# A change to a kernel

A Trainium2 kernel in raw Bass. Each change is traced through the code before it is run; then its result is given, and at the end why.

## The inputs

From the reference program:

~~~python
D_MODEL = 1024
BATCH = 1
SEQ = 512
DEPTH = 1
PLE_DIM = 256
HEAD_DIM = 64
A_Q_HEADS = 8
A_KV_HEADS = 2
A_GROUP = A_Q_HEADS // A_KV_HEADS
A_WINDOW = 128
B_HEADS = 8
B_PATTERNS = ((128, 1), (512, 4), (2048, 16))
N_HEADS_TOTAL = A_Q_HEADS + B_HEADS
A_Q = A_Q_HEADS * HEAD_DIM
A_KV = A_KV_HEADS * HEAD_DIM
B_W = B_HEADS * HEAD_DIM
D_IN = A_Q + 2 * A_KV + 3 * B_W
D_MIX = A_Q + B_W
D_FF = 2816
NUM_BUCKETS = 32
MAX_DISTANCE = 2048
BLOCK = 128
EPS = 1e-6
NEG_INF = -1e30
DEPTH_2 = 2
CTX_LEN = 256
GRID_W = 64
FOURIER_WIDTH = D_MODEL // 4
N_FOURIER_HEADS = 4
FOURIER_HEAD_DIM = FOURIER_WIDTH // N_FOURIER_HEADS
V_HEAD_DIM = 64
QK_NOPE_DIM = 64
QK_ROPE_DIM = 32
QK_HEAD_DIM = QK_NOPE_DIM + QK_ROPE_DIM
N_MLA_HEADS = (D_MODEL - FOURIER_WIDTH) // V_HEAD_DIM
MLA_WIDTH = N_MLA_HEADS * V_HEAD_DIM
Q_LORA_RANK = 384
KV_LORA_RANK = 128
MIX_WIDTH = FOURIER_WIDTH + MLA_WIDTH
IN_PROJ_WIDTH = FOURIER_WIDTH + Q_LORA_RANK + KV_LORA_RANK + QK_ROPE_DIM
def setup_inputs(seed=0):
    out = dict(first_inputs(seed))
    for name, value in second_inputs(seed + 1).items():
        if name != "x":
            out[name + "_2"] = value
    return out
def setup_inputs(seed=0):
    import zlib
    import numpy as np
    out = dict(_drawn_inputs(seed))
    spreads = {}
    factors = {'sinks': 8.0,
     'ffn2_pre_g': 2.878,
     'ffn2_post_g': 4.119,
     'ple_pre_g': 5.462,
     'ctx_2': 7.904,
     'c_ctx_2': 2.847,
     'b_ada_2': 3.662,
     'g_mix_2': 8.0,
     'b_fourier_2': 8.0,
     'g_q_a_2': 8.0,
     'w_q_b_2': 3.04,
     'g_kv_a_2': 8.0,
     'g_ffn_2': 8.0,
     'b_dw_2': 8.0,
     'g_final_2': 2.829}
    for name, (base, spread) in spreads.items():
        noise = np.random.default_rng([zlib.crc32(name.encode()), seed]).standard_normal(out[name].shape)
        drawn = base * np.exp(spread * noise) if base else spread * noise
        out[name] = __import__('jax').numpy.asarray(drawn.astype(out[name].dtype))
    for name, factor in factors.items():
        out[name] = (out[name] * factor).astype(out[name].dtype)
    return out
~~~

## The kernel

This version passes the check below. Parts that the changes do not touch are left out, as marked.

~~~python
from contextlib import ExitStack
import math
import numpy as np
import concourse.bass as bass
from concourse import mybir
F32 = mybir.dt.float32
F32R = mybir.dt.float32r
ALU = mybir.AluOpType
ACT = mybir.ActivationFunctionType
AX_X = mybir.AxisListType.X
P = 128
D = 1024
KD = D // P
TL, TC = 512, 256
# ... lines 15 to 25 left out
MLA_H, NOPE, ROPE = 12, 64, 32
MLA_SCALE = (NOPE + ROPE) ** -0.5
NMOD = 48
# ... lines 29 to 65 left out
class Cols:
    def __init__(self):
        self.at, self.n = {}, 0
    def add(self, name, tiles):
        self.at[name] = self.n
        self.n += tiles
# ... lines 72 to 80 left out
class Role:
    def __init__(self, sem, primed=0):
        self.sem, self.n, self.primed = sem, primed, primed
# ... lines 84 to 87 left out
class Span:
    def __init__(self, sem, base):
        self.sem, self.base = sem, base
    def on(self, k):
        v = self.base + k + 1
        return self.sem, max(v, 0) if isinstance(v, int) else v
# ... lines 94 to 103 left out
def build(nc, d):
    ctx = ExitStack()
    with ctx:
# ... lines 107 to 109 left out
        def sb(name, shape, dt=F32, at=None):
            size = int(np.prod(shape[1:])) * 4
            if at is None:
                at = place["next"]
                place["next"] += (size + 31) // 32 * 32
                assert place["next"] <= top, name
            return nc.alloc_sbuf_tensor_at(name, shape, dt, offset=at)
        KB = 1024
# ... lines 118 to 120 left out
        mod = sb("mod", [P, 2, NMOD, 2])
        gains = sb("gains", [P, 2, 2, 2, KD])
# ... lines 123 to 130 left out
        cx = sb("cx", [P, KD, TC])
# ... lines 132 to 136 left out
        XN = place["next"]
        xnh = sb("xnh", [P, KD, TL], F32R)
        xnl = sb("xnl", [P, KD, TL], F32R)
        HM = place["next"]
        hmh = sb("hmh", [P, KF, TL], F32R)
        hml = sb("hml", [P, KF, TL], F32R)
        SH = place["next"]
# ... lines 144 to 152 left out
        rstd = sb("rstd", [P, TL], at=SH)
        tmp = sb("tmp", [P, 2, TL], at=SH + 2 * KB)
        nt = dict(sq=sb("nt_sq", [P, 4, TL], at=HM + 60 * KB), rstd=rstd, tmp=tmp)
        nt_r2 = dict(nt, rstd=r2)
        fsb = sb("fsb", [P, 4, TL], at=XN)
        pn_ffn = dict(sq=sb("pf_sq", [P, 4, TL], at=XN + 8 * KB), rstd=rstd, tmp=tmp)
        pn_hm = dict(sq=sb("ph_sq", [P, 4, TL], at=HM + 48 * KB), rstd=rstd, tmp=tmp)
        f_hm = sb("f_hm", [P, KD, TL], at=HM + 72 * KB)
# ... lines 161 to 169 left out
        kh = sb("kh", [P, 10, TL], F32R, at=HM + 32 * KB)
        kl = sb("kl", [P, 10, TL], F32R, at=HM + 52 * KB)
        vh = sb("vh", [P, 4, 6 * 192], F32R, at=HM + 72 * KB)
        vl = sb("vl", [P, 4, 6 * 192], F32R, at=HM + 90 * KB)
        vt1 = sb("vt1", [P, TL], at=AR)
        sp = [sb(f"sp{i}", [P, 1280], at=at) for i, at in enumerate((AR, HM + 108 * KB))]
# ... lines 176 to 181 stand in the diff
        q2 = sb("q2", [96, MLA_H, TL], at=HM)
        k2 = sb("k2", [96, MLA_H, TL + TC], at=HM + 24 * KB)
        v2 = sb("v2", [P, 6, MLA_H * HD], at=HM + 60 * KB)
        qst2 = sb("qst2", [96, 2, TL], at=HM + 78 * KB)
        p2 = sb("p2", [P, 2, TL + TC], at=HM + 82 * KB)
        pt2 = sb("pt2", [P, 2, TL + TC], at=SH)
# ... lines 188 to 201 left out
        ps = ctx.enter_context(nc.psum_tensor("ps", [P, 8, TL], F32))
# ... lines 203 to 211 left out
        s_block2 = sem("block2_loads")
# ... lines 213 to 234 left out
        def col(name, n=0):
            return cols[:, bass.ds(COLS.at[name] + n, 1)]
# ... lines 237 to 255 left out
        def ring_act(e, base, n, evac=lambda j, i: None):
            def step(j, i):
                e.wait_ge(*used.on(base + BODY * i + j))
                evac(j, i)
                split_hi(e, base + j + HL, i)
            units(e, n, BODY, step)
        def ring_dve(e, base, n, evac=lambda j, i: None):
# ... lines 263 to 278 left out
        def dense(e, out, w, acts, T, kb=KD, wait_k=None):
# ... lines 280 to 295 left out
        class Setup:
            LOADS = 6
            def __init__(self):
                self.const = r["const"].span(4)
                self.negs = r["negs"].span(1)
                self.silu = r["silu_c"].span(1)
                self.first = None
                self.mm, self.relx = r["tab_mm"].span(1), r["relx"].span(1)
                self.tsb = r["tab_sb"].span(1)
# ... lines 305 to 346 left out
            def pe(self, e):
                e.wait_ge(*self.const.on(3))
# ... lines 349 to 357 left out
            def dve(self, e):
                self.wait(e)
                for s in range(RAW):
                    for n in range(4 * s, 4 * s + 4):
                        self.first.dve_scaled(e, n)
                    split_lo(e, s)
            def dve_rest(self, e):
                for s in range(RAW, HL):
                    split_lo(e, s)
                e.tensor_scalar(negs[:], negs[:], -1.0, None, ALU.mult).then_inc(self.negs.sem, 1)
        class Norm:
            def __init__(self, srcs, ready, T, dim, t, gain=None, shift=None, outs=None, plain=None, bank=4, order=None):
# ... lines 370 to 381 left out
            def act_squares(self, e, first=0, last=None):
                for n in range(first, self.n if last is None else last):
                    self.ready(e, n)
                    if n >= 4:
                        e.wait_ge(*self.ss.on(n - 4))
                    e.activation(self.t["sq"][:, n % 4, 0:self.T], self.srcs[n], ACT.Square).then_inc(self.sq.sem, 1)
            def pe_stats(self, e, first=0, last=None):
                for n in range(first, self.n if last is None else last):
                    e.wait_ge(*self.sq.on(n))
                    e.matmul(ps[:, self.bank, 0:self.T], ones[:], self.t["sq"][:, n % 4, 0:self.T], start=n == 0,
                             stop=n == self.n - 1, skip_group_check=True).then_inc(self.ss.sem, 1)
            def act_std(self, e, half=False):
                e.wait_ge(*self.ss.on(self.n - 1))
                f = 4.0 if half else 1.0
                e.activation(self.t["rstd"][:, 0:self.T], ps[:, self.bank, 0:self.T], ACT.Sqrt,
                             scale=f / self.dim, bias=eps[:, int(half):int(half) + 1]).then_inc(self.std.sem, 1)
            def dve_rstd(self, e):
                e.wait_ge(*self.std.on(0))
                e.reciprocal(self.t["rstd"][:, 0:self.T], self.t["rstd"][:, 0:self.T]).then_inc(self.rs.sem, 1)
            def act_scaled(self, e, first=0, last=None):
                for at in range(first, self.n if last is None else last):
                    n = self.order[at]
                    self.ready(e, n)
                    e.activation(self.outs[0][:, n, :], self.srcs[n], ACT.Copy, scale=self.gain(n)).then_inc(self.hi.sem, 1)
                    if at >= 4:
                        e.wait_ge(*self.ss.on(at - 4))
                    e.activation(self.t["sq"][:, at % 4, :], self.srcs[n], ACT.Square).then_inc(self.sq.sem, 1)
            def dve_scaled(self, e, at):
                n = self.order[at]
                e.wait_ge(*self.hi.on(at))
# ... lines 412 to 438 stand in the diff
                    e.scalar_tensor_tensor(out=self.plain[:, n, 0:self.T], in0=self.srcs[n], scalar=self.gain(n),
                                           in1=self.t["rstd"][:, 0:self.T], op0=ALU.mult,
                                           op1=ALU.mult).then_inc(self.out.sem, 1)
        class Modulation:
            def __init__(self, l):
                self.l, self.first = l, take("ada", NMOD)
                self.prod, self.prod_d = r["prod"].span(NMOD), r["prod_d"].span(NMOD)
                self.acc = r["mod_acc"].span(2 * NMOD)
                self.mod, self.gain = r["mod"].span(1), r["gain"].span(4)
            def pool(self, e):
                e.wait_ge(*setup.silu.on(0))
                def tile(j, i):
                    a = 2 * i + j
                    e.wait_ge(ada_full[j], 16 * (self.first // 2 + 1) + 16 * i)
                    e.wait_ge(*self.acc.on(2 * a - 2))
                    e.tensor_tensor(prod[:], ada[:, j, :], silu_c[:, 0, :], ALU.mult).then_inc(self.prod.sem, 1)
                units(e, NMOD, 2, tile)
            def dve(self, e, a, slot):
                e.wait_ge(*self.prod.on(a))
                e.tensor_tensor(ada[:, slot, :], ada[:, slot, :], silu_c[:, 1, :], ALU.mult).then_inc(self.prod_d.sem, 1)
            def act(self, e, a, slot):
                for v, (done, p_) in enumerate(((self.prod, prod[:]), (self.prod_d, ada[:, slot, :]))):
                    e.wait_ge(*done.on(a))
                    e.activation(p_, p_, ACT.Copy, accum_out=mod[:, self.l, bass.ds(a, 1), v]).then_inc(self.acc.sem, 1)
            def finish(self, e):
                e.wait_ge(*self.acc.on(2 * NMOD - 1))
                l, c = self.l, COLS.at[f"b_ada{self.l}"]
                e.tensor_tensor(mod[:, l], mod[:, l], cols[:, c:c + NMOD].unsqueeze(2).broadcast_to([P, NMOD, 2]),
                                ALU.add).then_inc(self.mod.sem, 1)
                e.wait_ge(*self.mod.on(0))
                for st in range(2):
                    for w, (g0, g) in enumerate(((8, "g_mix"), (32, "g_ffn"))):
                        c = COLS.at[f"{g}{l}"]
                        e.scalar_tensor_tensor(out=gains[:, l, st, w, :], in0=mod[:, l, g0:g0 + KD, st], scalar=1.0,
                                               in1=cols[:, c:c + KD], op0=ALU.add, op1=ALU.mult) \
                            .then_inc(self.gain.sem, 1)
        class Tiles:
            def __init__(self, units_):
                self.units = units_
            def on(self, n):
# ... lines 479 to 492 stand in the diff
                if host is not None:
                    self.host, host.guest = host, self.norm
            def act(self, e):
                if self is first_pre:
                    setup.act_rest(e)
                    self.norm.act_std(e)
                    return setup.act_conditioning(e)
                if self.late:
                    self.norm.act_scaled(e)
# ... lines 502 to 508 stand in the diff
            def pe(self, e):
                if self is first_pre:
                    setup.pe_rest(e)
                if self.late:
# ... lines 513 to 515 left out
                if not self.tiles:
                    e.wait_ge(*self.host.out.on(KD - 1))
            def dve(self, e):
                if self is first_pre:
                    setup.dve_rest(e)
                if self.stats:
                    self.norm.dve_rstd(e)
                if self.tiles and not self.late:
# ... lines 524 to 532 stand in the diff
                self.out = Tiles([(on_dve, order.index(n)) for n in range(KD)])
            def act(self, e):
                self.norm.act_squares(e, self.early)
                self.norm.act_std(e, self.half)
            def add(self, e, n):
                at = self.order.index(n)
                e.wait_ge(*self.upd.on(at))
                e.tensor_tensor(x[:, n, :], x[:, n, :], self.norm.t["tmp"][:, at % 2, :], ALU.add) \
                    .then_inc(self.out.units[n][0].sem, 1)
# ... lines 542 to 560 stand in the diff
        class GateUp:
            def __init__(self, T, pre, conv=None, mods=None):
                self.T, self.pre, self.xn, self.conv, self.mods = T, pre, pre.out, conv, mods
                if pre.late:
# ... lines 565 to 571 left out
            def pe(self, e):
# ... lines 573 to 584 left out
                if self.pre.late:
                    def first(j, i):
# ... lines 587 to 632 left out
            def dve(self, e):
                T = self.T
                def make_h(m, q, val):
                    e.wait_ge(*self.sil.on(m))
                    e.wait_ge(*self.h_lo.on(m - 2))
                    if self.conv is None:
                        e.tensor_tensor(hbuf[:, q, 0:T], sil[:, 0:T], val, ALU.mult).then_inc(self.h.sem, 1)
                    else:
                        e.scalar_tensor_tensor(out=hbuf[:, q, 0:T], in0=val, scalar=col(f"b_dw{self.conv}", m + KF),
                                               in1=sil[:, 0:T], op0=ALU.add, op1=ALU.mult).then_inc(self.h.sem, 1)
                def lo(m, q):
                    e.wait_ge(*self.h_hi.on(m))
                    dst = (slice(None), bass.ds(m, 1), slice(0, T))
                    e.tensor_tensor(hml[dst].rearrange("p a t -> p (a t)"), hbuf[:, q, 0:T],
                                    hmh[dst].rearrange("p a t -> p (a t)").bitcast(F32),
                                    ALU.subtract).then_inc(self.h_lo.sem, 1)
                def conv(j, m, q):
# ... lines 650 to 652 left out
                    for k, (o, s, w) in enumerate(((slice(1, T), slice(0, T - 1), f"w_dw0{l}"),
# ... lines 654 to 656 left out
                        e.scalar_tensor_tensor(out=y[:, q, o], in0=ps[:, j, s], scalar=col(w, m + off), in1=y[:, q, o],
                                               op0=ALU.mult, op1=ALU.add).then_inc(dn.sem, 1)
                def step(j, i):
# ... lines 660 to 663 left out
                    if j % 2 == 1:
                        if self.conv is None:
                            e.tensor_tensor(up[:], ps[:, j, :], r2[:], ALU.mult).then_inc(self.us.sem, 1)
# ... lines 667 to 676 left out
                    else:
                        if self.conv is None:
                            e.wait_ge(*self.sil.on(m - 1))
                            e.tensor_tensor(gate[:], ps[:, j, :], r2[:], ALU.mult).then_inc(self.gs.sem, 1)
# ... lines 681 to 683 left out
                if self.pre.late:
                    e.wait_ge(*self.pre.norm.rs.on(0))
                units(e, 2 * KF, BODY, step)
        class Down:
            guest = None
            SH = KF // 2
            def __init__(self, T, gu, stream=None, gate=None, x_role=None):
# ... lines 691 to 705 left out
            def bank(self, n):
# ... lines 707 to 751 left out
            def update(self, e, hf):
                xs, T = self.stream
# ... lines 754 to 773 left out
        class Ffn:
            def __init__(self, l, pre_gain, post_gain, ready, post, order=tuple(range(KD))):
# ... lines 776 to 783 left out
                srcs = [fsb[:, n, :] if n < 4 else ps[:, n - 4, :] for n in range(KD)]
                self.post = down.post = PostNorm(srcs, f_ready, pn_ffn, lambda n: col(post_gain, n), True, 4, order)
            def pe(self, e):
                self.pre.pe(e)
                self.gu.pe(e)
                self.down.pe(e)
                self.post.pe(e)
            def act(self, e):
                self.pre.act(e)
                self.gu.act(e)
                self.down.act(e)
                self.post.act(e)
            def dve(self, e):
                self.pre.dve(e)
                self.gu.dve(e)
                self.down.dve(e)
                self.post.dve(e)
            def pool(self, e):
                self.gu.pool(e)
        class Attention:
            def __init__(self, heads, tt, tiles, q, k, v, qst, p, pt, mix, dk, scale, ready, q0=0, kslot=None,
# ... lines 805 to 933 left out
            def act(self, e):
                n = self.heads * self.tt
                for u in range(n + 2):
                    if u >= 2:
                        self.copy_rest(e, u - 2)
                    if u < n:
                        self.exponents(e, u)
        class MixTurn:
            def __init__(self, mix, n, tt, outs, ready):
                self.mix, self.n, self.tt = mix, n, tt
                self.outs, self.ready = outs, ready
                self.mm, self.hi, self.out = r["mt_mm"].span(n), r["mt_hi"].span(n), r["mt"].span(n)
# ... lines 946 to 953 left out
            def act(self, e):
                T = self.tt * P
                for c in range(self.n):
                    e.wait_ge(*self.mm.on(c))
                    e.activation(self.outs[0][:, c, 0:T], ps[:, c % 4, 0:T], ACT.Copy).then_inc(self.hi.sem, 1)
            def dve(self, e):
                T = self.tt * P
                for c in range(self.n):
                    e.wait_ge(*self.hi.on(c))
                    e.tensor_tensor(self.outs[1][:, c, 0:T], ps[:, c % 4, 0:T],
                                    self.outs[0][:, c, 0:T].bitcast(F32), ALU.subtract).then_inc(self.out.sem, 1)
        class Mixer1:
            EARLY, N, H, STEPS = 5, len(IN1), 16, 18
            BANKS = ((7,), (5,), (2,), (7,), (5,), (2,), (5,), (7,), (2, 5), (2, 5), (7, 5), (7, 5), (7,), (5,), (7,), (7,),
# ... lines 968 to 971 left out
            def __init__(self, xn):
# ... lines 973 to 998 left out
            def order(self, h):
# ... lines 1000 to 1004 left out
            def keys(self, h, qt):
                first = max(qt - 1, 0) if h < 8 else 0
                return first, (qt + 1 - first) * P
            def s_ap(self, h, qt):
                _, n = self.keys(h, qt)
                bank, at = (qt // 2, 256 * (qt % 2)) if h < 8 else ((1, 384), (2, 0), (1, 0), (0, 0))[qt]
# ... lines 1011 to 1014 left out
            def st(self, what, h, qt):
# ... lines 1016 to 1047 left out
            def scores(self, e, h):
# ... lines 1049 to 1055 left out
                for u, qt, bank_done in self.order(h):
                    if h > 0:
                        e.wait_ge(*self.cmb.on(bank_done - 4))
                    first, n = self.keys(h, qt)
# ... lines 1060 to 1064 left out
            def turn(self, e, h):
# ... lines 1066 to 1073 left out
                for b, width in enumerate(self.PT_GROUPS[b_head]):
                    if h > 0 and b < len(self.PT_GROUPS[int(h - 1 >= 8)]):
                        e.wait_ge(*self.lo.on(self.group(h - 1, b)))
                    for kt in range(4):
                        if not lo_col <= at[kt] < lo_col + width:
                            continue
                        for qt in range(kt, 4 if b_head else min(kt + 2, 4)):
                            first, _ = self.keys(h, qt)
# ... lines 1082 to 1086 left out
            def values(self, e, h):
                b_head, side = int(h >= 8), h % 2
# ... lines 1089 to 1126 left out
            def act_in(self, e, s):
                kind, j = IN1[s]
                e.wait_ge(*used.on(self.base + s))
                bank = self.BANKS[s][0]
# ... lines 1131 to 1197 left out
            def dve_in(self, e, s):
                kind, j = IN1[s]
                e.wait_ge(*used.on(self.base + s))
                bank, hi0 = self.BANKS[s][0], self.hi0[s]
# ... lines 1202 to 1208 left out
                elif kind == "k":
                    for side in range(2):
                        a = slice(HD * side, HD * side + HD)
                        e.wait_ge(*self.in_hi.on(hi0 + 2 * side + 1))
                        for half in range(2):
                            e.scalar_tensor_tensor(out=kl[HD * half:HD * half + HD, 2 * j + side, :], in0=ps[a, bank, :],
                                                   scalar=col("b_in", 8 + j)[a], in1=kh[a, 2 * j + side, :].bitcast(F32),
                                                   op0=ALU.add, op1=ALU.subtract).then_inc(self.in_lo.sem, 1)
# ... lines 1217 to 1224 left out
            def combine(self, e, h):
# ... lines 1226 to 1228 left out
                for u, qt, bank_done in self.order(h):
                    first, n = self.keys(h, qt)
                    at, g0 = self.p_at(h, qt), (3 - qt + first) * P
                    e.wait_ge(*self.S.on(bank_done))
                    e.tensor_tensor_reduce(out=sp[h % 2][:, at:at + n], in0=self.s_ap(h, qt), in1=strip[h % 2][:, g0:g0 + n],
                                           scale=-0.125, scalar=negs[:, h:h + 1], op0=ALU.add, op1=ALU.min,
                                           accum_out=self.st(0, h, qt)).then_inc(self.cmb.sem, 1)
# ... lines 1236 to 1238 left out
            def turned_lo(self, e, h):
                lo_col = 0
                for b, width in enumerate(self.PT_GROUPS[int(h >= 8)]):
                    e.wait_ge(*self.hi.on(self.group(h, b)))
                    e.tensor_tensor(self.pt(h, 1, lo_col, width), ps[:, 3 + b, 0:width],
                                    self.pt(h, 0, lo_col, width).bitcast(F32), ALU.subtract) \
                        .then_inc(self.lo.sem, 1)
# ... lines 1246 to 1271 left out
            def pool(self, e):
# ... lines 1273 to 1281 left out
                for h in range(self.H):
                    e.wait_ge(*self.rinv.on(h))
                    for qt in range(4):
                        _, n = self.keys(h, qt)
                        p_ = sp[h % 2][:, self.p_at(h, qt):self.p_at(h, qt) + n]
                        e.tensor_scalar(p_, p_, stat[:, 2, h % 2, qt:qt + 1], None, ALU.mult).then_inc(self.scl.sem, 1)
                    if h + 2 < 8:
                        self.sink_columns(e, h + 2)
        class OutProj:
            guest = post = None
            def __init__(self, T, acts, ready, stream=None, gate=None, x_role=None):
                self.T, self.acts, self.ready, self.stream, self.gate = T, acts, ready, stream, gate
                self.base = take("slabs", KD)
                self.out = r["ev_a"].span(KD) if gate is None else r[x_role].span(KD)
# ... lines 1296 to 1327 left out
            def dve(self, e):
                if self.gate is None:
                    return ring_dve(e, self.base, KD)
                xs, T = self.stream
                def evac(j, i):
                    n = BODY * i + j
                    xa = xs[:, bass.ds(n, 1), 0:T].rearrange("p a t -> p (a t)")
                    e.scalar_tensor_tensor(out=xa, in0=ps[:, j, 0:T], scalar=self.gate(n), in1=xa, op0=ALU.mult,
                                           op1=ALU.add).then_inc(self.out.sem, 1)
                ring_dve(e, self.base, KD, evac)
                if self.guest is not None:
# ... lines 1339 to 1345 stand in the diff
                self.sg, self.y = r["sg"].span(KD), r["y"].span(KD)
                self.p_hi, self.p_lo = r["p_hi"].span(1), r["p_lo"].span(1)
            def pe(self, e):
                for n in range(KD):
# ... lines 1350 to 1352 left out
                    if n == 0:
                        dense_and_sums(e, ps[:, 0, :], slab(self.base), self.pre).then_inc(used.sem, 1)
# ... lines 1355 to 1360 stand in the diff
                    for n in range(4):
                        e.wait_ge(*self.gs.on(4 + n))
# ... lines 1363 to 1368 left out
            def act(self, e):
                e.wait_ge(*self.mods.gain.on(3))
                for dst, src in ((cx, d["ctxT"]), (rope, d["rope"])):
                    e.dma_start(dst[:], src).then_inc(s_block2, 16)
                e.dma_start(p_raw[:], d["pT"]).then_inc(s_pload, 16)
                for n in range(KD):
                    e.wait_ge(*self.gs.on(n))
                    e.activation(sg[:, n, :], sg[:, n, :], ACT.Sigmoid).then_inc(self.sg.sem, 1)
                    split_hi(e, self.base + n + HL)
# ... lines 1378 to 1384 stand in the diff
                    e.wait_ge(*used.on(self.base + n))
                    e.tensor_tensor(sg[:, n, :], ps[:, n % 4, :], r2[:], ALU.mult).then_inc(self.gs.sem, 1)
                    split_lo(e, self.base + n + HL)
# ... lines 1388 to 1394 stand in the diff
                        else:
# ... lines 1396 to 1405 stand in the diff
                self.first = 0 if full else 5
                self.fin_hi, self.fin = r["fin_hi"].span(self.tt if full else 0), r["fin"].span(self.tt if full else 0)
# ... lines 1408 to 1410 left out
            def cq_ready(self, e, c):
                e.wait_ge(*self.cq.on(c if self.full else 0))
            def pe(self, e):
                T, acts = self.T, (xnh, xnl)
                by_k = lambda kb: e.wait_ge(*self.xn.on(kb))
                for k in range(self.first, 7):
                    s = self.base + k - self.first
                    e.wait_ge(*lo_done.on(s))
                    w = slab(s)
                    if k < 2:
# ... lines 1421 to 1427 left out
                    else:
                        if self.full:
# ... lines 1430 to 1437 stand in the diff
                    if k == 1:
                        for t in range(self.tt):
                            e.activation(finh[:, t, :], ps[:, t, 0:256], ACT.Copy).then_inc(self.fin_hi.sem, 1)
# ... lines 1441 to 1446 stand in the diff
                    s = self.base + k - self.first
                    e.wait_ge(*used.on(s))
                    if k == 1:
                        for t in range(self.tt):
                            e.wait_ge(*self.fin_hi.on(t))
# ... lines 1452 to 1457 stand in the diff
                    rotary_add(e, out, 0, T, self.rot, 0, self.kr)
                else:
# ... lines 1460 to 1464 left out
        def rotary(e, out, bank, slot, T, rot):
            e.tensor_tensor(rt2[64:96, slot, 0:T], ps[96:128, bank, 0:T], rope[96:128, 0:T], ALU.mult).then_inc(rot.sem, 1)
            e.tensor_tensor(out, ps[64:96, bank, 0:T], rope[64:96, 0:T], ALU.mult).then_inc(rot.sem, 1)
        def rotary_add(e, out, slot, T, rot, n, done):
            e.wait_ge(*rot.on(n + 1))
            e.tensor_tensor(out, out, rt2[64:96, slot, 0:T], ALU.add).then_inc(done.sem, 1)
        class Fourier:
            def __init__(self, l, T, inp, nq, nkv):
# ... lines 1473 to 1478 left out
            def pe(self, e):
                T, tt = self.T, self.tt
                e.wait_ge(*self.inp.fin.on(tt - 1))
                e.wait_ge(*self.inp.kr.on(0))
# ... lines 1483 to 1554 left out
        class NormOnly:
            def __init__(self, norm):
                self.norm = norm
            def act(self, e):
                self.norm.act_squares(e)
                self.norm.act_std(e)
                self.norm.act_hi(e)
            def pe(self, e):
                self.norm.pe_stats(e)
            def dve(self, e):
                self.norm.dve_rstd(e)
                self.norm.dve_tiles(e)
        class QProj:
            def __init__(self, T, norm, rotate, four):
                self.T, self.norm, self.rotate, self.four = T, norm, rotate, four
                self.base = take("slabs", MLA_H // 2)
                self.a = r["ev_a"].span(MLA_H)
                self.v = r["q_add"].span(MLA_H if rotate else 0)
                self.rot = r["rot"].span(2 * MLA_H if rotate else 0)
# ... lines 1574 to 1610 left out
        class KVProj:
            guest = None
            def __init__(self, T, norm, key0, after=None):
                self.T, self.tt, self.norm, self.key0, self.after = T, T // P, norm, key0, after
                self.base = take("slabs", 2)
                n = MLA_H // 2 + self.tt
                self.vt = r["vt"].span(self.tt)
                self.a, self.v = r["ev_a"].span(n), r["ev_d"].span(n)
            def pe(self, e):
                T = self.T
                e.wait_ge(*self.norm.out.on(0))
                if self.after is not None:
                    e.wait_ge(*self.after.a.on(MLA_H - 1))
                    if self.after.rotate:
                        e.wait_ge(*self.after.rot.on(2 * MLA_H - 1))
# ... lines 1626 to 1638 left out
                for t in range(self.tt):
                    last = MLA_H // 2 + t - 2 if t >= 2 else (5 if t == 0 else 3)
                    e.wait_ge(*self.a.on(last))
                    e.wait_ge(*self.v.on(last))
# ... lines 1643 to 1686 left out
        class Final:
            def __init__(self, ready):
                self.norm = Norm([x[:, n, :] for n in range(KD)], ready, TL, D, nt, lambda n: col("g_final", n),
                                 plain=yout)
            def act(self, e):
                self.norm.act_squares(e)
                self.norm.act_std(e)
                for n in range(KD):
                    e.wait_ge(*self.norm.out.on(n))
                    e.dma_start(d["out"][:, n, :], yout[:, n, :]).then_inc(s_out, 16)
                e.wait_ge(s_out, 16 * KD)
            def pe(self, e):
                self.norm.pe_stats(e)
            def dve(self, e):
                self.norm.dve_rstd(e)
                self.norm.dve_plain(e)
# ... lines 1703 to 1709 stand in the diff
                self.norm = NormOnly(nk)
                self.kv = KVProj(TC, nk, TL)
            def pe(self, e):
                self.pre.pe(e)
                self.inp.pe(e)
                self.norm.pe(e)
                self.kv.pe(e)
            def act(self, e):
                self.pre.act(e)
                self.inp.act(e)
                self.norm.act(e)
                self.inp.act_spread(e)
                self.kv.act(e)
            def dve(self, e):
                self.pre.dve(e)
                self.inp.dve(e)
# ... lines 1726 to 1735 stand in the diff
                          lambda n: col(f"g_q{l}", n), zero, (cnh, cnl))
                nk = Norm([cq[:, 3, 0:T]], lambda e, n: inp.cq_ready(e, 3), T, P, nt2, lambda n: col(f"g_kv{l}", n),
                          zero, (cnh[:, 3:4, :], cnl[:, 3:4, :]), bank=7)
                four = self.four = Fourier(l, T, inp, nq, nk)
                qp = self.qp = QProj(T, nq, st == 0, four)
# ... lines 1741 to 1746 left out
                def ready(e):
# ... lines 1748 to 1757 left out
                    e.wait_ge(*four.four.on(1))
                    e.wait_ge(*turn.out.on(5))
                acts = [(xnh[:, k, 0:T], xnl[:, k, 0:T]) for k in range(2)] + \
# ... lines 1761 to 1767 stand in the diff
                self.kv.pe(e)
                self.att.pe(e)
# ... lines 1770 to 1776 stand in the diff
                self.kv.act(e)
                self.att.act(e)
# ... lines 1779 to 1785 stand in the diff
                self.kv.dve(e)
                self.att.dve(e)
# ... lines 1788 to 1791 left out
                self.att.pool(e)
        class LatentFfn:
# ... lines 1794 to 1800 stand in the diff
                self.pre.pe(e)
                self.gu.pe(e)
                self.down.pe(e)
            def act(self, e):
                self.pre.act(e)
                self.gu.act(e)
                self.down.act(e)
            def dve(self, e):
                self.pre.dve(e)
                self.gu.dve(e)
                self.down.dve(e)
# ... lines 1812 to 1814 left out
        after = lambda sp: (lambda e, n: e.wait_ge(*sp.on(n)))
        ffn1 = Ffn(0, "ffn1_pre_g", "ffn1_post_g", lambda e, n: e.wait_ge(x_full[n // 2], 16), None)
        first_pre = ffn1.pre
        setup.first = first_pre.norm
# ... lines 1819 to 1822 left out
        f_tiles = [f_hm[:, n, :] for n in range(KD)]
        post1 = outp.post = PostNorm(f_tiles, after(outp.out), pn_hm, lambda n: col("attn_post_g", n), False, KD, sums=KD - 1)
# ... lines 1825 to 1832 stand in the diff
        c_kv = Keys(1, after(c_ffn.down.out), host=x_ffn0.down)
        x_mix1 = Mixer(1, 0, after(x_ffn0.down.out), host=c_kv.kv)
        x_ffn1 = LatentFfn(1, 0, x_mix1.out.out)
        last = Final(after(x_ffn1.down.out))
# ... lines 1837 to 1866 left out
        def _(e):
# ... lines 1868 to 1871 left out
            outp.pe(e)
            post1.pe(e)
# ... lines 1874 to 1880 stand in the diff
            x_ffn0.pe(e)
            c_kv.pe(e)
            x_mix1.pe(e)
            x_ffn1.pe(e)
            last.pe(e)
        @block.scalar
        def _(e):
# ... lines 1888 to 1891 left out
            outp.act(e)
            post1.act(e)
# ... lines 1894 to 1900 stand in the diff
            x_ffn0.act(e)
            c_kv.act(e)
            x_mix1.act(e)
            x_ffn1.act(e)
            last.act(e)
        @block.vector
        def _(e):
# ... lines 1908 to 1911 left out
            outp.dve(e)
            post1.dve(e)
# ... lines 1914 to 1920 stand in the diff
            x_ffn0.dve(e)
            c_kv.dve(e)
            x_mix1.dve(e)
            x_ffn1.dve(e)
            last.dve(e)
# ... lines 1926 to 1946 left out
    T = (TL, TC)[st]
# ... lines 1948 to 2035 left out
~~~

## The check

Each version is built for the chip and then run in the instruction-level simulator with its race detector on. The run must end, and the outputs must be finite and agree with the reference within bounds. A version can fail by a data race, a semaphore race, a deadlock, NaN or inf, wrong values, a read of memory that it has not written, or a refusal by the build. The simulator fills memory that was never written with NaN and refuses most reads of bytes that still belong to an earlier tile.

## Change 1, to the kernel above

~~~diff
--- before.py
+++ after.py
@@ -176,6 +176,8 @@
         strip = [sb(f"strip{i}", [P, TL], at=at) for i, at in enumerate((AR + 5 * KB, HM + 113 * KB))]
         assert HM + 115 * KB <= top
         sg = sb("sg", [P, KD, TL], at=HM)
+        f_e = sb("f_e", [P, KD, TL], at=HM + 20 * KB)
+        nt_c = dict(sq=nt["sq"], rstd=sb("rstd_c", [P, TC], at=HM + 104 * KB), tmp=sb("tmp_c", [P, 2, TC], at=HM + 105 * KB))
         p_raw = sb("p_raw", [P, 2, TL], at=HM + 36 * KB)
         ph = sb("ph", [P, 2, TL], F32R, at=HM + 40 * KB)
         pl = sb("pl", [P, 2, TL], F32R, at=HM + 44 * KB)
@@ -412,27 +414,28 @@
                 e.scalar_tensor_tensor(out=self.outs[1][:, n, :], in0=self.srcs[n], scalar=self.gain(n),
                                        in1=self.outs[0][:, n, :].bitcast(F32), op0=ALU.mult,
                                        op1=ALU.subtract).then_inc(self.out.sem, 1)
-            def act_hi(self, e):
-                for n in range(self.n):
+            def act_hi(self, e, first=0, last=None):
+                for n in range(first, self.n if last is None else last):
                     e.wait_ge(*self.tmp.on(n))
                     e.activation(self.outs[0][:, n, 0:self.T], self.t["tmp"][:, n % 2, 0:self.T], ACT.Identity,
                                  bias=self.shift(n)).then_inc(self.hi.sem, 1)
-            def dve_tiles(self, e):
+            def dve_tiles(self, e, first=0, last=None):
+                last = self.n if last is None else last
                 e.wait_ge(*self.rs.on(0))
                 def lo(n):
                     e.wait_ge(*self.hi.on(n))
                     e.scalar_tensor_tensor(out=self.outs[1][:, n, 0:self.T], in0=self.t["tmp"][:, n % 2, 0:self.T],
                                            scalar=self.shift(n), in1=self.outs[0][:, n, 0:self.T].bitcast(F32),
                                            op0=ALU.add, op1=ALU.subtract).then_inc(self.out.sem, 1)
-                for n in range(self.n):
+                for n in range(first, last):
                     if n >= 2:
                         e.wait_ge(*self.out.on(n - 2))
                     e.scalar_tensor_tensor(out=self.t["tmp"][:, n % 2, 0:self.T], in0=self.srcs[n],
                                            scalar=self.gain(n), in1=self.t["rstd"][:, 0:self.T],
                                            op0=ALU.mult, op1=ALU.mult).then_inc(self.tmp.sem, 1)
-                    if n >= 1:
+                    if n > first:
                         lo(n - 1)
-                lo(self.n - 1)
+                lo(last - 1)
             def dve_plain(self, e):
                 e.wait_ge(*self.rs.on(0))
                 for n in range(self.n):
@@ -479,14 +482,14 @@
                 sp, k = self.units[n]
                 return sp.on(k)
         class PreNorm:
-            def __init__(self, stream, ready, gain, shift, post=None, std_free=lambda e: None, host=None, whole=False,
-                         late=False):
+            def __init__(self, stream, ready, gain, shift, post=None, host=None, whole=False, late=False,
+                         t=None, bank=4):
                 xs, T = stream
                 self.late = late
                 self.norm = Norm([xs[:, n, 0:T] for n in range(KD)], ready, T, D,
-                                 nt_r2 if late else pn_ffn if whole else nt, gain, shift, (xnh, xnl),
-                                 order=post.order if late and post else None)
-                self.out, self.std_free = self.norm.out, std_free
+                                 t or (nt_r2 if late else pn_ffn if whole else nt), gain, shift, (xnh, xnl),
+                                 bank=bank, order=post.order if late and post else None)
+                self.out = self.norm.out
                 self.stats, self.tiles = host is None, not whole
                 if late and post is not None:
                     post.next = self.norm
@@ -502,7 +505,6 @@
                     return self.norm.act_std(e)
                 if self.stats:
                     self.norm.act_squares(e)
-                    self.std_free(e)
                     self.norm.act_std(e)
                 if self.tiles:
                     self.norm.act_hi(e)
@@ -524,9 +526,9 @@
                     self.norm.dve_tiles(e)
         class PostNorm:
             def __init__(self, srcs, ready, t, gain, half, early=0, order=tuple(range(KD)),
-                         sums=0):
+                         sums=0, bank=4):
                 self.sums = sums
-                self.norm = Norm(srcs, ready, TL, D, t, gain)
+                self.norm = Norm(srcs, ready, TL, D, t, gain, bank=bank)
                 self.half, self.early, self.gain, self.order, self.next = half, early, gain, order, None
                 self.upd = r["upd"].span(KD)
                 on_dve = r["x"].span(KD)
@@ -542,19 +544,21 @@
             def pe(self, e):
                 self.norm.pe_stats(e, self.sums)
             def dve(self, e):
+                self.norm.dve_rstd(e)
+                self.updates(e)
+            def updates(self, e, first=0, last=KD):
                 m = self.norm
-                m.dve_rstd(e)
                 e.wait_ge(*m.rs.on(0))
-                for at, n in enumerate(self.order):
+                for at, n in list(enumerate(self.order))[first:last]:
                     if at >= 2:
                         e.wait_ge(*self.out.on(self.order[at - 2]))
                     e.scalar_tensor_tensor(out=m.t["tmp"][:, at % 2, :], in0=m.srcs[n], scalar=self.gain(n),
                                            in1=m.t["rstd"][:], op0=ALU.mult, op1=ALU.mult).then_inc(self.upd.sem, 1)
-                    if at >= 1:
+                    if at > first:
                         self.add(e, self.order[at - 1])
                     if at >= 2 and self.next is not None:
                         self.next.dve_scaled(e, at - 2)
-                self.add(e, self.order[KD - 1])
+                self.add(e, self.order[last - 1])
                 if self.next is not None:
                     self.next.dve_scaled(e, KD - 2)
                     self.next.dve_scaled(e, KD - 1)
@@ -1339,7 +1343,7 @@
                     self.guest.dve_rstd(e)
         class Embed:
             def __init__(self, pre, mods):
-                self.pre, self.mods = pre, mods
+                self.pre, self.mods, self.guest = pre, mods, None
                 self.gs = r["gs"].span(KD)
                 self.base = take("slabs", 10)
                 self.e = r["e"].span(6)
@@ -1355,6 +1359,10 @@
                         self.pre.norm.pe_stats(e, KD - 1)
                     else:
                         dense(e, ps[:, n % 4, :], slab(self.base + n), (xnh, xnl), TL).then_inc(used.sem, 1)
+                    if n == 3:
+                        self.guest.pe_stats(e, 0, 4)
+                    if n == 5:
+                        self.guest.pe_stats(e, 4)
                 e.wait_ge(*self.p_lo.on(0))
                 for s in range(2):
                     e.wait_ge(*lo_done.on(self.base + KD + s))
@@ -1378,7 +1386,15 @@
                     if n == 3:
                         e.wait_ge(s_pload, 16)
                         e.activation(ph[:], p_raw[:], ACT.Copy).then_inc(self.p_hi.sem, 1)
-                ring_act(e, self.base + KD, 2)
+                    if n == 2:
+                        self.guest.act_squares(e, 0, 4)
+                    if n == 4:
+                        self.guest.act_squares(e, 4)
+                    if n == 6:
+                        self.guest.act_std(e)
+                for s in range(2):
+                    self.guest.act_hi(e, 4 * s, 4 * s + 4)
+                    ring_act(e, self.base + KD + s, 1)
             def dve(self, e):
                 e.wait_ge(*self.pre.norm.rs.on(0))
                 for n in range(KD):
@@ -1388,7 +1404,10 @@
                     if n == 3:
                         e.wait_ge(*self.p_hi.on(0))
                         e.tensor_tensor(pl[:], p_raw[:], ph[:].bitcast(F32), ALU.subtract).then_inc(self.p_lo.sem, 1)
+                    if n == 6:
+                        self.guest.dve_rstd(e)
                 for s in range(2):
+                    self.guest.dve_tiles(e, 4 * s, 4 * s + 4)
                     for n in range(4):
                         if n < 3:
                             e.wait_ge(*self.e.on(3 * s + n))
@@ -1396,10 +1415,11 @@
                             e.wait_ge(*used.on(self.base + KD + s))
                         if s == 0:
                             e.wait_ge(*self.sg.on(4 * s + n))
-                        e.tensor_tensor(f_hm[:, 4 * s + n, :], sg[:, 4 * s + n, :], ps[:, n, :], ALU.mult) \
+                        e.tensor_tensor(f_e[:, 4 * s + n, :], sg[:, 4 * s + n, :], ps[:, n, :], ALU.mult) \
                             .then_inc(self.y.sem, 1)
                     split_lo(e, self.base + KD + s + HL)
         class LatentIn:
+            side = None
             def __init__(self, T, xn, key0, rotate, full):
                 self.T, self.tt, self.xn, self.key0, self.rotate, self.full = T, T // P, xn, key0, rotate, full
                 self.base = take("slabs", 7 if full else 2)
@@ -1430,8 +1450,13 @@
                             e.wait_ge(*self.fin.on(0))
                         mm = dense(e, ps[:, 0, 0:T], w, acts, T)
                     mm.then_inc(used.sem, 1)
+                    if self.side is not None and k < 2:
+                        e.wait_ge(*emb.y.on(KD - 1))
+                        self.side.norm.pe_stats(e, 4 * k, 4 * k + 4)
             def act(self, e):
                 T = self.T
+                if self.side is not None:
+                    self.side.norm.act_squares(e, 0, 4)
                 for k in range(self.first, 7):
                     s = self.base + k - self.first
                     e.wait_ge(*used.on(s))
@@ -1441,6 +1466,10 @@
                     if 2 <= k < 6:
                         e.activation(cq[:, k - 2, 0:T], ps[:, (5, 6, 7, 4)[k - 2], 0:T], ACT.Copy).then_inc(self.cq.sem, 1)
                     split_hi(e, s + HL)
+                    if self.side is not None and k == 0:
+                        self.side.norm.act_squares(e, 4)
+                    if self.side is not None and k == 1:
+                        self.side.norm.act_std(e)
             def dve(self, e):
                 T = self.T
                 for k in range(self.first, 7):
@@ -1452,6 +1481,10 @@
                             e.tensor_tensor(finl[:, t, :], ps[:, t, 0:256], finh[:, t, :].bitcast(F32),
                                             ALU.subtract).then_inc(self.fin.sem, 1)
                     split_lo(e, s + HL)
+                    if self.side is not None and k == 1:
+                        self.side.norm.dve_rstd(e)
+                    if self.side is not None and 2 <= k < 6:
+                        self.side.updates(e, 2 * k - 4, 2 * k - 2)
                 out = k2[64:96, 0, self.key0:self.key0 + T]
                 if self.rotate:
                     rotary(e, out, 0, 0, T, self.rot)
@@ -1703,7 +1736,7 @@
         class Keys:
             def __init__(self, l, x_ready, host):
                 self.pre = PreNorm((cx, TC), x_ready, lambda n: gains[:, l, 1, 0, n:n + 1], lambda n: mod[:, l, n, 1:2],
-                                   None, lambda e: None, host, True)
+                                   None, host, True)
                 inp = self.inp = LatentIn(TC, self.pre.out, TL, False, False)
                 nk = Norm([cq[:, 3, 0:TC]], lambda e, n: inp.cq_ready(e, 3), TC, P, nt2, lambda n: col(f"g_kv{l}", n),
                           lambda n: col("zero", n), (cnh[:, 3:4, :], cnl[:, 3:4, :]), bank=7)
@@ -1726,10 +1759,11 @@
                 self.norm.dve(e)
                 self.kv.dve(e)
         class Mixer:
-            def __init__(self, l, st, x_ready, std_free=lambda e: None, host=None):
+            def __init__(self, l, st, x_ready, host=None, pre=None):
                 T, xs, key0 = ((TL, x, 0), (TC, cx, TL))[st]
-                self.pre = PreNorm((xs, T), x_ready, lambda n: gains[:, l, st, 0, n:n + 1],
-                                   lambda n: mod[:, l, n, st:st + 1], None, std_free, host)
+                self.own_pre = pre is None
+                self.pre = pre or PreNorm((xs, T), x_ready, lambda n: gains[:, l, st, 0, n:n + 1],
+                                          lambda n: mod[:, l, n, st:st + 1], None, host)
                 inp = self.inp = LatentIn(T, self.pre.out, key0, st == 0, True)
                 zero = lambda n: col("zero", n)
                 nq = Norm([cq[:, c, 0:T] for c in range(3)], lambda e, n: inp.cq_ready(e, n), T, 3 * P, nt,
@@ -1761,7 +1795,8 @@
                     [(m2h[:, k, 0:T], m2l[:, k, 0:T]) for k in range(6)]
                 self.out = OutProj(T, acts, mixed, (xs, T), lambda n: mod[:, l, bass.ds(16 + n, 1), st], ("x", "cx")[st])
             def pe(self, e):
-                self.pre.pe(e)
+                if self.own_pre:
+                    self.pre.pe(e)
                 self.inp.pe(e)
                 self.four.pe(e)
                 self.qp.pe(e)
@@ -1770,7 +1805,8 @@
                 self.turn.pe(e)
                 self.out.pe(e)
             def act(self, e):
-                self.pre.act(e)
+                if self.own_pre:
+                    self.pre.act(e)
                 self.inp.act(e)
                 self.four.act(e)
                 self.qp.act(e)
@@ -1779,7 +1815,8 @@
                 self.turn.act(e)
                 self.out.act(e)
             def dve(self, e):
-                self.pre.dve(e)
+                if self.own_pre:
+                    self.pre.dve(e)
                 self.inp.dve(e)
                 self.four.dve(e)
                 self.qp.dve(e)
@@ -1794,7 +1831,7 @@
             def __init__(self, l, st, x_done, host=None, whole=False):
                 T, xs = ((TL, x), (TC, cx))[st]
                 self.pre = PreNorm((xs, T), lambda e, n: e.wait_ge(*x_done.on(n)), lambda n: gains[:, l, st, 1, n:n + 1],
-                                   lambda n: mod[:, l, 24 + n, st:st + 1], None, lambda e: None, host, whole)
+                                   lambda n: mod[:, l, 24 + n, st:st + 1], None, host, whole)
                 self.gu = GateUp(T, self.pre, conv=l)
                 self.down = Down(T, self.gu, (xs, T), lambda n: mod[:, l, 40 + n, st:st + 1], ("x", "cx")[st])
             def pe(self, e):
@@ -1825,8 +1862,13 @@
         ffn2 = Ffn(1, "ffn2_pre_g", "ffn2_post_g", after(post1.out), post1, (4, 5, 6, 7, 0, 1, 2, 3))
         pre2 = PreNorm((x, TL), after(ffn2.post.out), lambda n: col("ple_pre_g", n), lambda n: col("zero", n), ffn2.post, late=True)
         emb = Embed(pre2, ffn2.gu.mods)
-        post2 = PostNorm(f_tiles, after(emb.y), pn_hm, lambda n: col("ple_post_g", n), False)
-        c_mix = Mixer(0, 1, lambda e, n: e.wait_ge(s_block2, 32), lambda e: e.wait_ge(*post2.out.on(KD - 1)))
+        c_pre = PreNorm((cx, TC), lambda e, n: e.wait_ge(s_block2, 32), lambda n: gains[:, 0, 1, 0, n:n + 1],
+                        lambda n: mod[:, 0, n, 1:2], t=nt_c, bank=5)
+        emb.guest = c_pre.norm
+        post2 = PostNorm([f_e[:, n, :] for n in range(KD)], after(emb.y), pn_hm, lambda n: col("ple_post_g", n), False,
+                         bank=3)
+        c_mix = Mixer(0, 1, None, pre=c_pre)
+        c_mix.inp.side = post2
         x_mix0 = Mixer(0, 0, after(post2.out), host=c_mix.out)
         c_ffn = LatentFfn(0, 1, c_mix.out.out, host=x_mix0.out)
         x_ffn0 = LatentFfn(0, 0, x_mix0.out.out, host=c_ffn.down, whole=True)
@@ -1874,7 +1916,6 @@
             ffn2.pe(e)
             pre2.pe(e)
             emb.pe(e)
-            post2.pe(e)
             c_mix.pe(e)
             x_mix0.pe(e)
             c_ffn.pe(e)
@@ -1894,7 +1935,6 @@
             ffn2.act(e)
             pre2.act(e)
             emb.act(e)
-            post2.act(e)
             c_mix.act(e)
             x_mix0.act(e)
             c_ffn.act(e)
@@ -1914,7 +1954,6 @@
             ffn2.dve(e)
             pre2.dve(e)
             emb.dve(e)
-            post2.dve(e)
             c_mix.dve(e)
             x_mix0.dve(e)
             c_ffn.dve(e)
~~~

### Trace

1. The diff, in order.
 - Buffers: `f_e` covers HM+20..36 KB (8×512×4 = 16 KB). `nt_c` has `rstd_c` at HM+104..105 KB, `tmp_c` at HM+105..107 KB, and sq shared with `nt` (HM+60..68 KB).
 - `Norm.act_hi` and `dve_tiles` gain `first`/`last`.
 - `PreNorm` loses `std_free` and gains `t` and `bank`. `PostNorm` gains `bank` and a separate `updates`.
 - `Embed` hosts a guest norm (`c_pre`, bank 5) on PE, ACT and DVE. Its products go to `f_e` instead of `f_hm`.
 - `LatentIn` gains `side` (`post2`, bank 3) on three engines.
 - `Mixer` may take a ready `pre`. `post2.pe/act/dve` calls go, and so does the std_free wait on `post2.out`.

2. Can the guest deadlock in `Embed`? ACT n=2 issues squares 0..3 after gs(2). PE at n=3 issues its dense, then stats 0..3. ACT n=4 issues squares 4..7, needing ss(0..3), and PE n=5 issues stats 4..7. ACT n=6 issues `act_std`, needing ss(7) from PE n=5. DVE n=6 issues gs(6) and the low split, then `dve_rstd` waits on std. ACT reaches std after gs(6), which DVE has already issued. No cycle is formed.

3. Do split tile calls count correctly? `dve_tiles(0,4)` makes tmp 0..3, with lo(0..2) inside and lo(3) at the end. `dve_tiles(4,8)` starts at n=4 and waits out(2); slot 0 was last read by lo(2). At n=5 it waits out(3), then lo(4) follows; lo(7) closes. `act_hi(4,8)` waits tmp(4..7). Totals are 8 per semaphore, unchanged.

4. `act_hi` writes `xnh[:, 0..3, 0:256]` at s=0. Is PE still reading `xnh` for Embed's eight denses? ACT waits tmp(0), which DVE issues after gs(7), and gs(7) waits `used.on(self.base + 7)`. PE has finished with xn by then, since the next denses take the p operands. Closed by that `used` wait.

5. Is `f_e` free of its neighbours? sg ends at HM+16 KB and p_raw begins at HM+36 KB. `k2` slot 0, columns 512..767, lies at HM+26..27 KB, inside `f_e` tile 3. In the printed order the DVE k2 output comes after the k loop, and `updates(6,8)` at k=5 ends with `add`, which waits upd(7). All f_e reads are complete before that point.

6. Guest reads: cx arrives by the two DMAs on `s_block2`, and `ready` waits 32, the full count of both. The gain operand sits behind `gain.on(3)` on ACT, before those DMAs, so it is also behind the guest's later chain. `rstd_c` is written by `act_std` before the DVE reciprocal reads it. These are sound.

7. Side chain in `LatentIn`: ACT issues squares 0..3 after y(0..3). PE k=0 issues stats 0..3, ACT k=0 issues squares 4..7 behind ss(0..3), PE k=1 issues stats 4..7, ACT k=1 issues std, DVE k=1 issues rstd. DVE runs updates at k=2 (0,2), k=3 (2,4), k=4 (4,6), k=5 (6,8). `updates(2,4)` at at=2 waits out(order[0]), which was added earlier. All eight adds occur, and no cycle appears.

8. Bank 3 for `post2`: Embed's y(7) reads bank 3, and PE waits `emb.y.on(KD - 1)` before the stats. That guards bank 3. Which wait guards banks 0 and 1, which the k=0 and k=1 products use? ACT at k=1 reads `ps[:, t, 0:256]` for t in 0..tt-1, and tt = 2 for T=256, so PE fills banks 0 and 1.

9. Embed's tail on DVE at s=1, in order: `dve_tiles(4, 8)`, then y(4) = sg × `ps[:, 0, :]`, y(5) from bank 1, y(6) from bank 2, y(7) from bank 3. PE at s=1 fills banks 0, 1, 2, 3, signalling e(3), e(4), e(5) and used(base+9). With `post2.pe(e)` gone, PE's next work is `c_mix.inp.pe`, since `own_pre` is False.

10. The waits in front of the k=0 matmuls are `lo_done.on(s)` and the by-k wait on `xn`, here `c_pre.norm.out`.
 - out(0..3) arrive at Embed s=0. out(4..7) arrive at s=1 but inside `dve_tiles(4, 8)`, ahead of y(4..7). Even out(7) therefore says nothing about y(4).
 - The slab is emb.base+10. DVE splits slab base+KD+s+HL after each s, so the split follows y(7) only if HL = 1. HL is not printed, but `Setup.dve` scales four tiles for each of RAW slabs of an eight-tile norm, giving RAW = 2, and `range(RAW, HL)` continues from there. With HL = 2 the split comes after s=0; with 3 or more it comes inside the n loop. Both precede y(4).

11. In the old order, `post2.pe` came between, and its stats waited sq(7), which waited y(7). That carried banks 0..3 being read. The removed block took this wait along. The new `e.wait_ge(*emb.y.on(KD - 1))` stands after `mm.then_inc(used.sem, 1)`, so the k=0 matmuls have already been issued.

12. Run by hand: PE finishes the bank 3 dense of s=1, finds xn(0) and the slab ready, and starts k=0 into bank 0. DVE may still be in tiles 4..7, each pair waiting on ACT, with y(4) not started. PE then overwrites bank 0, or collides with its read. The Trainium skill's PSUM page says TensorE writing a bank × quadrant that VectorE reads raises an error, and that nothing arbitrates. The skill's overview page also says that engines synchronize only through semaphores.

13. Lines 1421 to 1427, which issue the k<2 matmuls, are left out, as are 1363 to 1368 in Embed's PE. A wait on y(4..7) there would have been redundant in the old order and cannot be assumed. The Embed lines cannot wait y(4..7) before the s=1 matmuls that produce them.

14. Weighing: the buffers, counts and chains close, but the k=0 write of banks 0 and 1 against y(4) and y(5) has no ordering in the printed lines. The race detector should meet it before any value comparison. Wrong values would be the later consequence. The forecast is a data race on PSUM between TensorE and VectorE.

Verdict before the run: it fails with a data race (chance of passing: 14 in 100).

### Result

The version failed with a data race.

~~~text
PsumBankConflict: PSUM bank conflict (core 0): DVE READ(ps) and the earlier PE WRITE(ps) both use PSUM bank 0, partitions 0-31, and nothing orders them: the earlier instruction is PE instruction #4665 and engine DVE is only synchronized with PE instructions through #4638.
Prior Instruction I-3957 :  PE Matmult out=[dt.float32@ps_set:[[4096, 128], [1, 256]]] in=[dt.float32r@whi_63_set+256:[[4096, 128], [1, 256]], dt.float32r@xnl_67_set+512:[[4096, 128], [1, 128]]] start_tensor_calc=False stop_tensor_calc=False tile_size=(128, 128) tile_position=(0, 0) 
Current Instruction I-15217 : DVE TensorTensor wait:S[e]>=4 out=[dt.float32@f_e_104_set+2048:[[4096, 128], [1, 512]]] in=[dt.float32@sg_103_set+2048:[[4096, 128], [1, 512]], dt.float32@ps_set:[[4096, 128], [1, 512]]] op=AluOpType.mult  update:S[y]++1
~~~

## Trying a fix

Steps 10 and 11 found it. The unordered pair is PE #4665, a k=0 matmul into bank 0, and DVE's y(4), which writes `f_e`+2048 (tile 4); DVE knows PE only through #4638. The `emb.y` wait must precede the k=0 matmuls; ahead of the loop it also covers k=1.

~~~diff
--- before.py
+++ after.py
@@ -1434,4 +1434,6 @@
                 T, acts = self.T, (xnh, xnl)
                 by_k = lambda kb: e.wait_ge(*self.xn.on(kb))
+                if self.side is not None:
+                    e.wait_ge(*emb.y.on(KD - 1))
                 for k in range(self.first, 7):
                     s = self.base + k - self.first
@@ -1452,5 +1454,4 @@
                     mm.then_inc(used.sem, 1)
                     if self.side is not None and k < 2:
-                        e.wait_ge(*emb.y.on(KD - 1))
                         self.side.norm.pe_stats(e, 4 * k, 4 * k + 4)
             def act(self, e):
~~~

After y(7), DVE has read all four banks, so the k=0 and k=1 products and the bank 3 sums follow those reads. No cycle arises: y(7) needs only Embed matmuls and guest tiles, all issued before this wait on their engines. The remaining risk is a fault that the first one hid: the left-out buffers written by `LatentIn`, or those near `rstd_c`, may overlap the side chain's memory. A pass is more likely than not. Chance of passing: 80 in 100.

The patched version passed the check.

The run confirms that with y(7) ahead of the loop the check ends cleanly; the patched version was not run on a chip. The patch cures the fault with slightly more order than needed: y(4) and y(5) read banks 0 and 1, so if the left-out lines 1421 to 1427 write only those banks at k=0, a wait on y(5) would do there, with the wait on y(7) kept before the bank 3 sums. The forecast's "needs only Embed matmuls and guest tiles" is false: DVE also passes `sg` waits and `split_lo`. The ACT calls that feed these stand in `Embed` as well, and the run ended, so the conclusion that no cycle arises stands. Calling #4665 "a k=0 matmul" rests partly on left-out lines.

## Why change 1 failed

A matmul that reuses a PSUM bank on the same 32-partition quadrants must be ordered after the last read of the contents it replaces, and a count of norm tiles made before that read says nothing of it. Formerly `post2.pe(e)` protected banks 0 and 1: its last statistic needed a square that waited y(7). On a chip the accesses could collide, which the PSUM page says is not arbitrated, or an earlier write could replace the product.

The trace in hindsight. Steps 8 to 12 decided it and hold: bank 3 guarded, banks 0 and 1 not, and the removed `post2.pe(e)` having carried the wait. Step 6 is loose, since one of the two `s_block2` DMAs loads `cx` and the other `rope`. Step 10 leaned on the unprinted HL, and step 13 noted the left-out matmul lines; the result settles that no wait there orders y(4) before the write to bank 0. The patched version supports the closures in steps 2 to 7 for the simulator only.

To carry over. When a change removes or moves an engine's waits, list every PSUM bank whose last read they covered, and check that some ordering, new or already there, puts that read before the next matmul into the same bank and quadrants.
